# A change to a kernel

A Trainium2 kernel in raw Bass. Each change is traced through the code before it is run; then its result is given, and at the end why.

## The inputs

From the reference program:

~~~python
D_MODEL = 2048
BATCH = 1
SEQ = 256
DEPTH = 2
N_EVEN = (DEPTH + 1) // 2
N_ODD = DEPTH // 2
N_MEM = 256
RMS_EPS = 1e-6
D_FF = 4 * D_MODEL
DN_HEADS = 8
DN_HEAD_DIM = 128
DN_WIDTH = DN_HEADS * DN_HEAD_DIM
DN_CONV = 3
DN_CHUNK = 64
SC_WIDTH = D_MODEL - DN_WIDTH
SC_CONV = 3
EV_IN = 4 * DN_WIDTH + 4 * DN_HEADS + 3 * SC_WIDTH
EV_OUT = DN_WIDTH + SC_WIDTH
DSA_PATTERNS = ((128, 1), (512, 4), (2048, 16))
DSA_GROUPS = len(DSA_PATTERNS)
DSA_HEADS_PER_GROUP = 4
DSA_HEAD_DIM = 128
DSA_HEADS = DSA_GROUPS * DSA_HEADS_PER_GROUP
DSA_QKV = DSA_HEADS * DSA_HEAD_DIM
DSA_OUT = DSA_HEADS_PER_GROUP * DSA_HEAD_DIM
REL_BUCKETS = 32
REL_MAX_DIST = 1024
NEG_INF = -1e30
RW_HEADS = 8
RW_HEAD_DIM = 64
RW_WIDTH = RW_HEADS * RW_HEAD_DIM
RW_DECAY_LORA = 64
RW_AAA_LORA = 64
RW_GATE_LORA = 128
RW_SPLITS = (RW_WIDTH, RW_WIDTH, RW_WIDTH, RW_DECAY_LORA, RW_DECAY_LORA, RW_AAA_LORA, RW_AAA_LORA, RW_GATE_LORA)
RW_IN = sum(RW_SPLITS)
RW_GN_EPS = 64e-5
XA_HEADS = 4
~~~

The reference program's inputs, by name, type and shape:

~~~text
x: float32 [1, 256, 2048]
mem: float32 [1, 256, 2048]
rel_bias: float32 [32, 12]
norm_mix: float32 [2, 2048]
norm_xattn: float32 [2, 2048]
norm_mem: float32 [2, 2048]
norm_ffn: float32 [2, 2048]
xa_wq: float32 [2, 2048, 512]
xa_wk: float32 [2, 2048, 512]
xa_wv: float32 [2, 2048, 512]
xa_wo: float32 [2, 512, 2048]
xa_qn: float32 [2, 128]
xa_kn: float32 [2, 128]
ffn_w1: float32 [2, 2048, 8192]
ffn_w2: float32 [2, 8192, 2048]
ev_w_in: float32 [1, 2048, 7200]
ev_w_out: float32 [1, 2048, 2048]
dn_conv: float32 [1, 3072, 3]
dn_a_log: float32 [1, 2, 8]
dn_dt_bias: float32 [1, 2, 8]
dn_norm: float32 [1, 128]
sc_conv: float32 [1, 1024, 3]
od_w_in: float32 [1, 2048, 6528]
od_w_out: float32 [1, 1024, 2048]
ca_qn: float32 [1, 128]
ca_kn: float32 [1, 128]
rw_mu: float32 [1, 1920]
rw_w0: float32 [1, 2, 512]
rw_w2: float32 [1, 2, 64, 512]
rw_a0: float32 [1, 2, 512]
rw_a2: float32 [1, 2, 64, 512]
rw_g2: float32 [1, 128, 512]
rw_k_k: float32 [1, 512]
rw_k_a: float32 [1, 512]
rw_r_k: float32 [1, 8, 64]
rw_ln_w: float32 [1, 512]
rw_ln_b: float32 [1, 512]
~~~

## The kernel

This version passes the check below. Parts that the changes do not touch are left out, as marked.

~~~python
from contextlib import ExitStack
import concourse.bass as bass
from concourse import mybir
P = 128
D = 2048
S = 256
NT = S // P
KD = D // P
RAW = 4
SPLIT = 4
AHEAD = SPLIT
UNIT = 1024
# ... lines 13 to 21 left out
MULT, ADD, SUB, MAX = ALU.mult, ALU.add, ALU.subtract, ALU.max
DN_H = 8
DN_W = DN_H * P
DSA_G = 3
DSA_HG = 4
DSA_H = DSA_G * DSA_HG
# ... lines 28 to 32 left out
RW_H = 8
RW_N = 64
RW_W = RW_H * RW_N
RW_F = RW_W // P
# ... lines 37 to 52 left out
    at, chunk, unit = {}, 0, 0
    for name, chunks, units in GEMMS:
        at[name] = (chunk, unit)
# ... lines 56 to 58 left out
CONST_COLS = [
# ... lines 60 to 63 left out
PARAM_COLS = [
# ... lines 65 to 72 left out
    at, n = {}, 0
    for name, width in table:
        at[name] = slice(n, n + width)
# ... lines 76 to 79 left out
        self.engine, self.sem, self.n = engine, sem, 0
# ... lines 81 to 84 left out
def build(nc, x_in, mem_in, stream, small, wide, masks, bias_table, rel_bias, bias_line, bias_rows, x_out):
    starts, n_chunks, n_units = gemm_starts()
    C, n_const = columns(CONST_COLS)
    Q, n_param = columns(PARAM_COLS)
    WD, n_wide = columns(WIDE_COLS)
    ctx = ExitStack()
    with ctx:
        def sem(name):
            return ctx.enter_context(nc.semaphore(name))
        at = [1152]
# ... lines 95 to 103 left out
        const = place("const", [P, n_const])
        par = place("par", [P, n_param])
# ... lines 106 to 130 left out
        bank = [ctx.enter_context(nc.psum_tensor(f"bank{i}", [P, 512], F32)) for i in range(8)]
        aux = bank[4:]
# ... lines 133 to 142 left out
        def W(at, *shape):
            return view(work, at, *shape)
        def H(at, *shape):
            return view(hwork, at, *shape)
        def R(at, *shape):
            return view(rwork, at, *shape)
        def M(at, *shape):
            return view(mwork, at, *shape)
# ... lines 151 to 154 left out
        ident = const[:, C["ident"]]
# ... lines 156 to 193 left out
        s_bt_in, s_bias_m, s_bias_s, s_bias_out = (sem(n) for n in ("s_bt_in", "s_bias_m", "s_bias_s", "s_bias_out"))
        s_bias_in = [sem("s_bias_in0"), sem("s_bias_in1")]
        s_bias_line = sem("s_bias_line")
        s_pool_set = sem("s_pool_set")
        s_oss, s_oms0, s_osd0 = (sem(n) for n in ("s_oss", "s_oms0", "s_osd0"))
        s_ok, s_okt, s_okT_a, s_okT_d = (
            sem(n) for n in ("s_ok", "s_okt", "s_okT_a", "s_okT_d"))
        s_ol, s_onm, s_oexp, s_op, s_opt, s_optT, s_opv, s_oyc = (
            sem(n) for n in ("s_ol", "s_onm", "s_oexp", "s_op", "s_opt", "s_optT", "s_opv", "s_oyc"))
        s_tables, s_rw, s_rtanh, s_rwm, s_rlw0, s_lw, s_rgm, s_rgs, s_ram, s_ra, s_rvt, s_rv = (
            sem(n) for n in ("s_tables", "s_rw", "s_rtanh", "s_rwm", "s_rlw0", "s_lw", "s_rgm", "s_rgs", "s_ram", "s_ra", "s_rvt", "s_rv"))
        s_kk0, s_kksq, s_kkm, s_kkms, s_kksd, s_kk, s_kd, s_pr, s_prm, s_bon = (
            sem(n) for n in ("s_kk0", "s_kksq", "s_kkm", "s_kkms", "s_kksd", "s_kk", "s_kd", "s_pr", "s_prm", "s_bon"))
# ... lines 207 to 219 left out
        def wait_chunks_taken(eng, chunk):
            for parity in range(2):
                n = (chunk + 1 - parity) // 2
                if n:
                    eng.wait_ge(s_taken[parity], 2 * n)
# ... lines 225 to 236 left out
        def pe_keep_busy(out, n):
            for _ in range(n):
                nc.tensor.matmul(out[:, 0:256], lhsT=ident, rhs=const[:, 0:256], start=True, stop=True)
# ... lines 240 to 253 left out
        def hi_upto(act, n):
            while next_hi[0] < min(n, n_units):
                write_hi(act, next_hi[0])
                next_hi[0] += 1
        def lo_upto(dve, n):
            while next_lo[0] < min(n, n_units):
                write_lo(dve, next_lo[0])
                next_lo[0] += 1
        class Gemm:
# ... lines 263 to 308 left out
            def column_chunk(self, c, tiles=4, k_ready=None, after_unit=None):
                acc = self.banks(c)
                for i in range(tiles):
                    for j in range(2):
                        n = c * self.per + 2 * i + j
                        w_hi, w_lo = self.unit(n)
                        used = 1
                        if (i, j) == (tiles - 1, 1) and tiles < 4:
                            used += 2 * (4 - tiles)
                            self.unit(n + used - 1)
                        for kk in range(8):
                            k = 8 * j + kk
                            if k_ready and i == 0:
                                k_ready(k)
                            cols = slice(kk * P, (kk + 1) * P)
                            out = acc[i // 2][:, (i % 2) * S:(i % 2 + 1) * S]
                            nc.tensor.matmul(out, lhsT=w_hi[:, cols], rhs=hT_hi[:, k, :], start=k == 0, stop=False)
                            nc.tensor.matmul(out, lhsT=w_hi[:, cols], rhs=hT_lo[:, k, :], start=False, stop=False)
                            m = nc.tensor.matmul(out, lhsT=w_lo[:, cols], rhs=hT_hi[:, k, :], start=False, stop=k == KD - 1)
                        m.then_inc(s_used, used)
                        if after_unit:
                            after_unit(2 * i + j)
        def wide_bank(g, i):
            return bank[2 * (g % 2) + 4 * (i // 2) + i % 2]
        def chunk_done(name, c):
            return starts[name][1] + UNITS_OF[name] * (c + 1)
        def chunk_banks(name, c):
            parity = (starts[name][0] + c) % 2
            return bank[2 * parity:2 * parity + 2], s_taken[parity]
# ... lines 338 to 360 left out
        def pe_norm(pe, name, before=()):
# ... lines 362 to 465 left out
        def pe_hT(pe, name, tiles=KD):
# ... lines 467 to 612 left out
        def pt_out(b):
            t, hp = b // 2, b % 2
            dst = xpT[:, :, 2 * hp:2 * hp + 2, t * P:(t + 1) * P].rearrange("p m i s -> p i m s")
            return dst, aux[b][:, :].rearrange("p (i m s) -> p i m s", i=2, s=P)
        def act_out_cross(act, l, out_name):
# ... lines 618 to 659 left out
            for n, b in enumerate(XB):
                t, hp = b // 2, b % 2
                act.wait_ge(s_xnm, 4 * l + n + 1)
                for i in range(2):
                    j = t * XA_H + 2 * hp + i
                    nc.scalar.activation(xp[:, t, 2 * hp + i, :], aux[b][:, i * S:(i + 1) * S], ACT.Exp,
                                         bias=xa_nm[:, j:j + 1], scale=xa_rq[:, j:j + 1],
                                         accum_out=xa_sum[:, j:j + 1]).then_inc(s_xexp, 1)
# ... lines 668 to 674 left out
            for n, b in enumerate(XB):
# ... lines 676 to 678 left out
                dst, src = pt_out(b)
# ... lines 680 to 695 left out
        def dve_out_cross(dve, l, out_name):
            start = {n: starts[n][1] for n in (out_name, f"mem_k{l}", f"xa_q{l}", f"mem_v{l}")}
            for c in range(4):
                if c == 3 and l == 0:
                    lo_upto(dve, chunk_done(out_name, c) + AHEAD)
                    dve.wait_ge(s_mm, 3)
                    nc.vector.tensor_scalar(mm_ms, mm_ss, 1.0 / D, RMS_EPS, MULT, ADD).then_inc(s_mm, 1)
# ... lines 703 to 756 left out
            for n, b in enumerate(XB):
# ... lines 758 to 760 left out
                dst, src = pt_out(b)
                nc.vector.tensor_copy(dst, src).then_inc(s_xpt_d, 1)
# ... lines 763 to 774 left out
        def dve_add_to_x(dve, name, c):
# ... lines 776 to 778 left out
            for t in range(NT):
                cols = x[:, t, c * 512:(c + 1) * 512]
                nc.vector.tensor_tensor(cols, cols, banks[t][:, :], ADD).then_inc(taken, 1)
# ... lines 782 to 801 left out
        def act_ffn(act, l):
            name = f"ffn{l}"
            hi_upto(act, starts[name][1] + AHEAD)
            def one_turn(turn, last):
                for c in range(FF_CHUNKS):
# ... lines 807 to 812 left out
                    for i in range(4):
                        nc.scalar.activation(relu[:, c % 2, i * S:(i + 1) * S], wide_bank(g, i)[:, S:2 * S],
                                             ACT.Copy).then_inc(s_um, 1)
# ... lines 816 to 819 left out
                    nc.scalar.activation(u_hi[:, 4 * c:4 * c + 4, :].rearrange("p k s -> p (k s)"), relu[:, c % 2],
                                         ACT.Square).then_inc(s_uh, 1)
# ... lines 822 to 828 left out
        def dve_ffn(dve, l):
            name = f"ffn{l}"
            lo_upto(dve, starts[name][1] + AHEAD)
            def one_turn(turn, last):
                for c in range(FF_CHUNKS):
# ... lines 834 to 848 left out
                    for t in range(NT):
                        cols = x[:, t, (c - 4) * 512:(c - 3) * 512]
                        nc.vector.scalar_tensor_tensor(out=cols, in0=banks[t][:, :], scalar=linv[:, t:t + 1], in1=cols,
                                                       op0=MULT, op1=ADD).then_inc(taken, 1)
# ... lines 853 to 932 left out
        def act_inv(act, group, views, between):
            _, Tt, Pm, _, Tf = views
            for level in range(1, LEVELS):
                for d in range(2):
# ... lines 937 to 940 left out
                    nc.scalar.activation(Pm[rows, d], aux[d][rows, 0:4 * HALF].rearrange("p (m n) -> p m n", n=HALF),
                                         ACT.Copy).then_inc(iv_ps, 1)
# ... lines 943 to 1008 left out
        def stat(at, n=32):
# ... lines 1010 to 1018 left out
        FIRST = (0, 1)
# ... lines 1020 to 1026 left out
        def act_rows_hi(act):
            act.wait_ge(s_head_pe, 2)
            nc.scalar.activation(rowsT.rearrange("p d s -> p (d s)"), aux[2][:, :], ACT.Copy).then_inc(s_head_act, 1)
        def dve_rows_lo(dve):
            dst = rowsT.rearrange("p d s -> p (d s)")[32:64]
            dve.wait_ge(s_head_act, 3)
            nc.vector.tensor_tensor(dst, aux[2][32:64, :], f32(dst), SUB).then_inc(s_head_dve, 1)
# ... lines 1034 to 1133 left out
        def pe_delta_pre(pe, hp, d, piece):
# ... lines 1135 to 1143 left out
            if hp == 1 and piece == "kk":
                wait_chunks_taken(pe, after("ev_sc"))
# ... lines 1146 to 1210 left out
        def take_turned(act, dst, first):
            act.wait_ge(s_kvt, first + 4)
            for b in range(4):
                out = dst.rearrange("p t (h e) -> p t h e", e=P)[:, :, 2 * b:2 * b + 2, :]
                nc.scalar.activation(out, aux[b][:, :].rearrange("p (t h e) -> p t h e", t=NT, e=P),
                                     ACT.Copy).then_inc(s_kv_a, 1)
        def act_even(act):
            nc.scalar.activation(ab_hi[:, :], par[:, Q["ab_w"]], ACT.Copy).then_inc(s_abw, 1)
            nc.scalar.activation(eye_r[:, :], ident, ACT.Copy)
            nc.scalar.activation(neg_r.rearrange("p d n -> p (d n)"), const[:, C["neg"]], ACT.Copy)
            nc.scalar.activation(pick[:, :], const[:, C["pick"]], ACT.Copy).then_inc(s_head_act, 1)
            def gates():
# ... lines 1223 to 1227 left out
                nc.scalar.activation(soft, soft, ACT.Ln, bias=1.0).then_inc(s_sp, 1)
            def silu(c):
                act.wait_ge(s_cv, c + 1)
                dst = (dn_qT, dn_kT, dn_vT)[c // 2][:, 4 * (c % 2):4 * (c % 2) + 4, :]
                nc.scalar.activation(dst, conv[c % 2], ACT.Silu).then_inc(s_silu, 1)
            for c in range(6):
# ... lines 1234 to 1240 left out
                for b in range(2):
                    nc.scalar.activation(stage[c % 2][:, 2 * b:2 * b + 2, 1:S + 1],
                                         banks[b][:, :].rearrange("p (h s) -> p h s", s=S), ACT.Copy).then_inc(taken, 1)
# ... lines 1244 to 1255 left out
            def take_cgate(c):
# ... lines 1257 to 1260 left out
                for b in range(2):
                    nc.scalar.activation(cgate[:, 2 * b:2 * b + 2, :], banks[b][:, :].rearrange("p (h s) -> p h s", s=S),
                                         ACT.Copy).then_inc(taken, 1)
            def square_turned(act):
                for b in range(4):
                    act.wait_ge(s_kvt, 9 + b)
                    for t in range(NT):
                        for i in range(2):
                            h = 2 * b + i
                            m = nc.scalar.activation(q_sq[:, t, h], aux[b][:, (2 * t + i) * P:(2 * t + i + 1) * P], ACT.Square,
                                                     accum_out=dn_ms[:, t, h:h + 1])
# ... lines 1272 to 1279 left out
            nc.scalar.activation(ecum, cum, ACT.Exp).then_inc(s_head_act, 1)
# ... lines 1281 to 1283 left out
            nc.scalar.activation(dn_sd, dn_ms, ACT.Sqrt).then_inc(s_head_act, 1)
# ... lines 1285 to 1307 left out
            for b in range(4):
                nc.scalar.activation(hT_hi[:, SC_TILE[b]:SC_TILE[b] + 2, :], yscT[:, 2 * b:2 * b + 2, :], ACT.Copy).then_inc(s_ysp, 1)
            act.wait_ge(s_oms, 1)
            nc.scalar.activation(o_sd, o_ms, ACT.Sqrt).then_inc(s_osd, 1)
            hi_upto(act, starts["ev_out"][1] + AHEAD + 2)
            act.wait_ge(s_o, 4)
            for b in range(4):
                act.wait_ge(s_yt, b + 1)
                nc.scalar.activation(hT_hi[:, DN_TILE[b]:DN_TILE[b] + 2, :], aux[b][:, :].rearrange("p (h s) -> p h s", s=S),
                                     ACT.Copy).then_inc(s_ysp, 1)
            act_out_cross(act, 0, "ev_out")
        def act_delta_pre(act, hp, d):
# ... lines 1320 to 1322 left out
            for m, t, j in each_of(hp, d):
                i_ = nc.scalar.activation(Dm[:, d, m], pre_banks(hp, d)["mask"][:, m * P:(m + 1) * P], ACT.Exp,
                                          bias=ncum[:, t, j:j + 1])
# ... lines 1326 to 1328 left out
            src = pre_banks(hp, d)["cum"][:, :].rearrange("p (i t s) -> p i t s", t=NT, s=P)[:, :, 1 - FIRST[d], :]
            nc.scalar.activation(eg[:, d], src, ACT.Exp).then_inc(s_eg, 1)
# ... lines 1331 to 1333 left out
        def act_delta_tail(act, hp, steps):
            for step in steps:
                ready, src, dst, done = ((s_vn1, 0, vn1, s_vn1s), (s_S, 1, S1, s_Ss), (s_vn2, 1, vn2, s_vn2s))[step]
                act.wait_ge(ready, hp + 1)
                nc.scalar.activation(dst.rearrange("p d i e -> p (d i) e"), four(bank[src]), ACT.Copy).then_inc(done, 1)
# ... lines 1339 to 1353 left out
        def dve_even(dve):
# ... lines 1355 to 1359 left out
            nc.vector.tensor_tensor(ab_lo[:, :], par[:, Q["ab_w"]], f32(ab_hi[:, :]), SUB).then_inc(s_abw, 1)
# ... lines 1361 to 1389 left out
            wait_chunks_taken(dve, after("ev_gate"))
# ... lines 1391 to 1425 left out
            nc.vector.tensor_scalar(dn_ms, dn_ms, 1e-6, None, ADD).then_inc(s_dsq, 1)
# ... lines 1427 to 1476 left out
            nc.vector.tensor_scalar(o_ms, o_ss, 1.0 / P, RMS_EPS, MULT, ADD).then_inc(s_oms, 1)
# ... lines 1478 to 1528 left out
        def pool_delta_values(pool, hp):
            if hp:
                pool.wait_ge(s_o, hp)
            for d in range(2):
                t1, t2 = FIRST[d], 1 - FIRST[d]
                root = slice(8 + 2 * hp, 10 + 2 * hp)
                for dst, src, w in ((vb1, dn_v[:, t1], dn_sd[:, t1, root]), (vb2, dn_v[:, t2], dn_sd[:, t2, root]),
                                    (kd1, dn_k[:, t1], per_dir(kds, t1, d, hp))):
                    v = src[:, 2 * hp * P:(2 * hp + 2) * P].rearrange("p (i e) -> p i e", e=P)
                    m = nc.gpsimd.tensor_tensor(dst[:, d], v, lanes(w, P), MULT)
# ... lines 1539 to 1548 left out
        def pool_even(pool):
            pool_delta_masks(pool, 0)
            for hp in range(DN_GROUPS):
                for level in range(2, MASKS):
                    if hp == 0 and level == 4:
                        wait_chunks_taken(pool, after("ev_sc"))
# ... lines 1555 to 1574 left out
        rel = st[0:NB, 112:112 + DSA_H]
# ... lines 1576 to 1579 left out
            for g in range(DSA_G):
                nc.tensor.matmul(bank[g + 1][0:DSA_HG, :], lhsT=rel[:, g * DSA_HG:(g + 1) * DSA_HG],
                                 rhs=btab[:, g, :], start=True, stop=True).then_inc(s_bias_m, 1)
        def act_bias(act):
            act.dma_start(rel[0:N_BUCKETS], rel_bias).then_inc(s_bt_in, 16)
            act.dma_start(btab, bias_table.rearrange("b (g n) -> b g n", g=DSA_G)).then_inc(s_bt_in, 16)
        def act_bias_out(act):
            for g in range(DSA_G):
                act.wait_ge(s_bias_m, g + 1)
                nc.scalar.activation(brow[:, g, :], bank[g + 1][0:DSA_HG, :], ACT.Copy).then_inc(s_bias_s, 1)
            act.wait_ge(s_bias_s, DSA_G)
            act.dma_start(bias_line.rearrange("(g h) n -> h g n", g=DSA_G), brow).then_inc(s_bias_line, 16)
# ... lines 1592 to 1606 stand in the diff
        def pe_window(pe):
            pe_hT(pe, "mix1")
            q, k, v = (Gemm(pe, n) for n in ("od_q", "od_k", "od_v"))
            def ssq(c):
                taken_of(pe, "od_q", c)
                for t in range(NT):
                    for i in range(4):
                        at = t * DSA_H + 4 * c + i
                        m = nc.tensor.matmul(aux[0][:, at:at + 1], lhsT=oq_sq[:, c % 2, i, t * P:(t + 1) * P],
                                             rhs=ones_col, start=True, stop=True)
                m.then_inc(s_oss, 1)
            q.column_chunk(0)
            q.column_chunk(1)
            ssq(0)
            q.column_chunk(2)
            ssq(1)
            k.row_chunk(0, hT_tile)
            ssq(2)
            k.row_chunk(1, hT_tile)
            k.row_chunk(2, hT_tile)
# ... lines 1627 to 1651 stand in the diff
                for g in range(DSA_G):
                    h = g * DSA_HG + hg
# ... lines 1654 to 1669 stand in the diff
                pe.wait_ge(s_optT, n + 1)
                if n >= 2:
                    pe.wait_ge(s_oyc, n - 1)
                for g in range(DSA_G):
                    for mt in range(NT):
                        h = g * DSA_HG + hg
                        m = nc.tensor.matmul(bank[p][:, 0:P], lhsT=ov[:, mt, h * P:(h + 1) * P],
# ... lines 1677 to 1682 stand in the diff
                pe.wait_ge(s_op, n + 1)
                if n:
                    pe.wait_ge(s_optT, n)
                for g in range(DSA_G):
                    for mt in range(NT):
                        j = 2 * g + mt
                        m = nc.tensor.transpose(bank[2 + j // 4][:, (j % 4) * P:(j % 4 + 1) * P],
                                                osc[n % 3][:, g, mt * P:(mt + 1) * P], ident)
                m.then_inc(s_opt, 1)
                if n:
                    mix(n - 1)
            mix(len(ITEMS) - 1)
        def act_window(act):
            act.wait_ge(s_gqk, 2)
            for c in range(3):
                banks, taken = chunk_banks("od_q", c)
                hi_upto(act, chunk_done("od_q", c) + AHEAD)
                act.wait_ge(s_used, chunk_done("od_q", c))
                if c == 2:
                    act.wait_ge(s_oss, 1)
                for b in range(2):
                    v = banks[b][:, :].rearrange("p (h s) -> p h s", s=S)
                    nc.scalar.activation(oq_sq[:, c % 2, 2 * b:2 * b + 2, :], v, ACT.Square)
                    nc.scalar.activation(oq[:, 4 * c + 2 * b:4 * c + 2 * b + 2, :], v, ACT.Copy, scale=gca).then_inc(taken, 1)
            for name, dst in (("od_k", ok), ("od_v", ov)):
                for c in range(3):
                    take_row_chunk(act, name, c, lambda t: dst[:, t, c * 512:(c + 1) * 512])
                    if name == "od_v" and c == 0:
                        act.wait_ge(s_oms0, 2)
# ... lines 1712 to 1721 stand in the diff
                for b in range(2):
# ... lines 1723 to 1751 stand in the diff
                nc.scalar.activation(oPT[:, p, 0:4, :], four(bank[2]), ACT.Copy)
                nc.scalar.activation(oPT[:, p, 4:6, :], bank[3][:, 0:256].rearrange("p (m s) -> p m s", s=P),
# ... lines 1754 to 1759 stand in the diff
            nc.vector.tensor_tensor(gca, par[:, Q["ca_qn"]], par[:, Q["ca_kn"]], MULT).then_inc(s_gqk, 1)
            nc.vector.tensor_scalar(mid_w, par[:, Q["rw_mu"]], -1.0, 1.0, MULT, ADD)
            nc.vector.tensor_scalar(side_w, par[:, Q["rw_mu"]], 0.5, None, MULT)
            nc.vector.tensor_scalar(one_ka, par[:, Q["rw_ka"]], -1.0, 1.0, MULT, ADD)
            for s_ in rstage:
                nc.vector.memset(s_[:, :, 0:1], 0.0)
                m = nc.vector.memset(s_[:, :, S + 1:S + 2], 0.0)
            m.then_inc(s_rw, 1)
            for c in range(3):
                lo_upto(dve, chunk_done("od_q", c) + AHEAD)
            for c in range(3):
                lo_upto(dve, chunk_done("od_k", c) + AHEAD)
                taken_of(dve, "od_k", c)
                dve_step(nc.vector.tensor_tensor(ok_sq, ok[:, :, c * 512:(c + 1) * 512], ok[:, :, c * 512:(c + 1) * 512], MULT))
                for t in range(NT):
                    m = nc.vector.reduce_sum(kss[:, t * DSA_H + 4 * c:t * DSA_H + 4 * c + 4],
                                             ok_sq[:, t, :].rearrange("p (h e) -> p h e", e=P), AX_X)
                dve_step(m)
            dve.wait_ge(s_oss, 3)
            nc.vector.tensor_scalar(oms, aux[0][:, 0:24], 1.0 / P, RMS_EPS, MULT, ADD).then_inc(s_oms0, 1)
            nc.vector.tensor_scalar(kms, kss, 1.0 / P, RMS_EPS, MULT, ADD).then_inc(s_oms0, 1)
            lo_upto(dve, chunk_done("od_v", 0) + AHEAD)
            dve.wait_ge(s_osd0, 1)
            dve_step(nc.vector.reciprocal(orq0, osd))
            dve_step(nc.vector.tensor_scalar(orq, orq0, HEAD_SCALE, None, MULT))
            dve_step(nc.vector.reciprocal(krs, ksd))
            kv = ok.rearrange("p t (h e) -> p (t h) e", e=P)
            nc.vector.tensor_tensor(kv, kv, lanes(krs, P), MULT).then_inc(s_ok, 1)
# ... lines 1788 to 1805 stand in the diff
                dve.wait_ge(s_ol, n + 1)
                dve.wait_ge(s_bias_in[t], 16)
                if n >= 3:
                    dve.wait_ge(s_opt, n - 2)
# ... lines 1810 to 1827 stand in the diff
                dve.wait_ge(s_oexp, n + 1)
                dve_step(nc.vector.reciprocal(ors[:, p:p + 1], osum[:, p:p + 1]))
                v = osc[n % 3].rearrange("p g m -> p (g m)")
                nc.vector.tensor_scalar(v, v, ors[:, p:p + 1], None, MULT).then_inc(s_op, 1)
                if n + 2 < len(ITEMS):
                    scores(n + 2)
        rT, krT, vrT, wagT = W(9216, RW_F, S), W(10240, RW_F, S), W(11264, RW_F, S), W(12288, 3, S)
        rstage = [W(13056 + 1032 * i, 4, S + 2) for i in range(2)]
        ln_wb = W(17664, 2, RW_W)
        kk0T, ksqT = (R(1024 * i, RW_F, S) for i in range(2))
        kn_wide = R(2048, NT * RW_H, RW_N)
        kn_ms, kn_sd, kn_r = (st[:, 496 + 16 * i:512 + 16 * i] for i in range(3))
        kkT, rv, lw, gout = W(0, RW_F, S), W(1024, NT, RW_W), W(2048, NT, 2, RW_W), W(4096, NT, RW_W)
        kdT, aT = W(5120, 2, RW_F, S), W(7168, 2, RW_F, S)
        wide_w = R(4096, 2560)
        w2, a2, g2, w0 = (wide_w[:, WD[n]] for n in ("w2", "a2", "g2", "w0"))
        rpr = W(16640, RW_F, S)
        MAT = [V(0, 2, 4, 4, P) for V in (R, H)]
        RA = [V(4096, 2, NT, 2, P) for V in (R, H)]
        btl, ktl = ([V(at, 2, NT, P) for V in (R, H)] for at in (5120, 5632))
        rw_Tt = [R(6144, 2, 4, P), W(11264, 2, 4, P)]
        Fx, BK = H(6144, 2, NT, 3, P), H(7680, 2, 2, P)
# ... lines 1850 to 1863 left out
        def pe_rwkv(pe):
            pe.wait_ge(s_oyc, len(ITEMS))
            pe.wait_ge(s_tables, 48)
            pe.wait_ge(s_rtanh, 1)
            for d in range(2):
                for t in range(NT):
                    nc.tensor.matmul(bank[4 + 2 * d + t][:, :], lhsT=wagT[64 * d:64 * d + 64, 0, t * P:(t + 1) * P],
                                     rhs=w2[64 * d:64 * d + 64, :], start=True, stop=True).then_inc(s_rwm, 1)
            pe.wait_ge(s_kkms, 2)
            for b in range(2):
                for i in range(2):
                    for t in range(NT):
                        at, f = slice((2 * i + t) * P, (2 * i + t + 1) * P), 2 * b + i
                        lengths = kn_wide[:, t * RW_H + 2 * f:t * RW_H + 2 * f + 2, :].rearrange("p h e -> p (h e)")
                        m = nc.tensor.matmul(bank[2 + b][:, at], lhsT=lengths, rhs=ident, start=True, stop=True)
                m.then_inc(s_kkm, 1)
            def learning_rates(fp):
                for d in range(2):
                    for i in range(2):
                        f = 2 * fp + i
                        m = nc.tensor.matmul(bank[d][:, i * S:(i + 1) * S],
                                             lhsT=a2[64 * d:64 * d + 64, f * P:(f + 1) * P],
                                             rhs=wagT[64 * d:64 * d + 64, 1, :], start=True, stop=True)
# ... lines 1887 to 1932 left out
            pe_out_cross(pe, 1, "od_out", 8, hT_tile, lambda k: pe.wait_ge(s_yT, 9 + k // 2),
# ... lines 1934 to 2041 left out
        def act_rwkv(act):
            def learning_rates(f):
                for d in range(2):
                    act.wait_ge(s_ram, 2 * (f // 2) + d + 1)
                    j = Q["rw_a0"].start + 4 * d + f
                    src = bank[d][:, (f % 2) * S:(f % 2 + 1) * S]
                    nc.scalar.activation(aT[:, d, f, :], src, ACT.Sigmoid, bias=par[:, j:j + 1]).then_inc(s_ra, 1)
            learning_rates(0)
            learning_rates(1)
            for d in range(2):
                act.wait_ge(s_rlw0, 2 * d + 2)
                nc.scalar.activation(lw[:, :, d], lw[:, :, d], ACT.Sigmoid).then_inc(s_lw, 1)
            for f in range(2, RW_F):
                learning_rates(f)
            for t in range(NT):
                act.wait_ge(s_rgm, t + 1)
                nc.scalar.activation(gout[:, t, :], bank[2 + t][:, :], ACT.Copy).then_inc(s_rgs, 1)
# ... lines 2059 to 2062 left out
            for f in range(RW_F):
                def between(slot):
# ... lines 2065 to 2072 left out
                    if f + 1 == RW_F and slot == 7:
                        act.wait_ge(s_o, 4 + RW_F - 1)
                        hi_upto(act, starts["od_out"][1] + AHEAD)
                    if f + 1 == RW_F and slot == 10:
                        act.wait_ge(s_oms, RW_F)
                        nc.scalar.activation(norm_of(gsd, 0, 3), norm_of(gms, 0, 3), ACT.Sqrt).then_inc(s_osd, 1)
# ... lines 2079 to 2081 left out
            act.wait_ge(s_o, 4 + RW_F)
            for b in range(2):
                nc.scalar.activation(hT_hi[:, 2 * b:2 * b + 2, :], ycT[:, 2 * b:2 * b + 2, :], ACT.Copy).then_inc(s_ysp, 1)
            for b in range(2):
                if b:
                    act.wait_ge(s_oms, RW_F + 1)
                    nc.scalar.activation(norm_of(gsd, 3, 1), norm_of(gms, 3, 1), ACT.Sqrt).then_inc(s_osd, 1)
                act.wait_ge(s_yt, b + 5)
                nc.scalar.activation(hT_hi[:, 4 + 2 * b:6 + 2 * b, :], aux[b][:, :].rearrange("p (h s) -> p h s", s=S),
                                     ACT.Copy).then_inc(s_ysp, 1)
            act_out_cross(act, 1, "od_out")
        def act_rwkv_pre(act, f, d):
# ... lines 2094 to 2096 left out
            nc.scalar.activation(Fx[:, d, :, 2, :], v[:, :, 0, :], ACT.Exp, scale=KAPPA).then_inc(s_rF, 1)
# ... lines 2098 to 2100 left out
        def act_rwkv_tail(act, f, step):
            c4 = lambda v: v.rearrange("p d i e -> p (d i e)")
            if step == 0:
                act.wait_ge(s_rbt, f + 1)
                nc.scalar.activation(BK.rearrange("p d k c -> p (d k) c"), four(bank[0]), ACT.Copy).then_inc(s_rBK, 1)
            elif step == 1:
                act.wait_ge(s_rz1, f + 1)
                nc.scalar.activation(c4(Z1), bank[1][:, 0:256], ACT.Copy).then_inc(s_rz1s, 1)
            else:
                ready, src, dst, scale, done = ((s_vn1, 1, U1, -1.0, s_vn1s), (s_kS, 1, Z2, 1.0, s_R),
                                                (s_vn2, 0, U2, -1.0, s_vn2s))[step - 2]
                act.wait_ge(ready, f + 5)
                nc.scalar.activation(c4(dst), bank[src][:, 0:256], ACT.Copy, scale=scale).then_inc(done, 1)
        def dve_shift(dve, src, dst, tile0, n):
            for i in range(n):
                m = nc.vector.tensor_scalar(dst[:, i], src[:, i, 1:S + 1], mid_w[:, tile0 + i:tile0 + i + 1], None, MULT)
            dve_step(m)
            for at in (0, 2):
                for i in range(n):
                    m = nc.vector.scalar_tensor_tensor(out=dst[:, i], in0=src[:, i, at:at + S],
                                                       scalar=side_w[:, tile0 + i:tile0 + i + 1], in1=dst[:, i],
                                                       op0=MULT, op1=ADD)
                if at == 0:
                    dve_step(m)
            m.then_inc(s_rw, 1)
        def dve_rwkv(dve):
            dve.wait_ge(s_oyc, len(ITEMS))
            dve.wait_ge(s_tables, 48)
            w0v = w0.rearrange("p (d n) -> p d n", d=2)
            for d in range(2):
                for t in range(NT):
                    dve.wait_ge(s_rwm, 2 * d + t + 1)
                    nc.vector.tensor_tensor(lw[:, t, d, :], bank[4 + 2 * d + t][:, :], w0v[:, d], ADD).then_inc(s_rlw0, 1)
            for b in range(2):
                dve.wait_ge(s_kkm, b + 2)
# ... lines 2136 to 2204 left out
        def dve_rwkv_bonus(dve, step):
            if step == 0:
                dve.wait_ge(s_kd, RW_F)
# ... lines 2208 to 2216 left out
        def dve_rwkv_pre(dve, f, d):
            dve.wait_ge(s_rF, 2 * f + d + 1)
            nc.vector.tensor_tensor(RA[f % 2][:, d, :, 0, :], f_cols(kkT, f), Fx[:, d, :, 1, :], MULT)
            nc.vector.tensor_tensor(RA[f % 2][:, d, :, 1, :], f_cols(rT, f), Fx[:, d, :, 0, :], MULT).then_inc(s_rRA, 1)
# ... lines 2221 to 2251 left out
        def dve_rwkv_variance(dve, f):
# ... lines 2253 to 2255 left out
            nc.vector.tensor_scalar(norm_of(gms, f, 1), norm_of(gvar, f, 1), 1.0 / RW_N, GN_EPS, MULT, ADD).then_inc(s_oms, 1)
# ... lines 2257 to 2262 left out
        def dve_rwkv_norm(dve, f, n, root):
# ... lines 2264 to 2269 left out
            nc.vector.tensor_tensor(Ytok[:, :, own], Ytok[:, :, own], y_add[:, :, own], ADD).then_inc(s_y, 1)
# ... lines 2271 to 2283 left out
        def pool_norm_weights(pool, step):
            row = lambda j: ln_wb[:, j].unsqueeze(1).broadcast_to([P, NT, RW_W])
            if step == 0:
# ... lines 2287 to 2289 left out
                pool.wait_ge(s_tables, 48)
# ... lines 2291 to 2331 left out
        def after(name):
            return starts[name][0] + dict((n, c) for n, c, _ in GEMMS)[name]
        @block.tensor
        def _(pe):
# ... lines 2336 to 2340 left out
            pe.wait_ge(s_tables, 16)
# ... lines 2342 to 2348 left out
        def _(act):
# ... lines 2350 to 2356 left out
            act.wait_ge(s_tables, 16)
# ... lines 2358 to 2360 left out
            wait_chunks_taken(act, after("ffn0"))
# ... lines 2362 to 2365 left out
        def _(dve):
            dve.wait_ge(s_x_in, 16)
            def first_tables():
                nc.vector.tensor_tensor(gqk, par[:, Q["xa_qn"]], par[:, Q["xa_kn"]], MULT).then_inc(s_gqk, 1)
                lo_upto(dve, 2)
            dve_norm(dve, "mix0", 0, first_tables)
            dve.wait_ge(s_tables, 16)
# ... lines 2373 to 2375 left out
            wait_chunks_taken(dve, after("ffn0"))
# ... lines 2377 to 2380 left out
        def _(pool):
            nc.gpsimd.memset(rel[N_BUCKETS:NB], NEG).then_inc(s_pool_set, 1)
            pool.wait_ge(s_load, 32)
            pool.wait_ge(s_tables, 16)
# ... lines 2385 to 2389 left out
    at, n = columns(CONST_COLS)
# ... lines 2391 to 2425 left out
def kernel(**inputs):
# ... lines 2427 to 2432 left out
    rw = a["od_w_in"][0][:, 3 * DSA_H * P:]
# ... lines 2434 to 2464 left out
        elif name in ("ev_qkv", "ev_sc", "od_q", "od_rw", "xa_q0", "xa_q1"):
# ... lines 2466 to 2470 left out
    tiles = lambda v: np.ascontiguousarray(v.reshape(-1, P).T)
    rows = lambda v: np.broadcast_to(v.reshape(1, -1), (P, v.size))
    at, n = columns(PARAM_COLS)
# ... lines 2474 to 2487 left out
    small[:, at["rw_kk"]], small[:, at["rw_ka"]] = tiles(a["rw_k_k"][0]), tiles(a["rw_k_a"][0])
    small[:, at["rw_rk"]] = tiles(a["rw_r_k"][0])
    at, n = columns(WIDE_COLS)
    wide = np.zeros((P, n), np.float32)
# ... lines 2492 to 2506 left out
    scratch = nc.dram_tensor("bias_rows", (DSA_H, P, 512), F32, kind="Internal").ap()
# ... lines 2508 to 2510 left out
~~~

## The check

Each version is built for the chip and then run in the instruction-level simulator with its race detector on. The run must end, and the outputs must be finite and agree with the reference within bounds. A version can fail by a data race, a semaphore race, a deadlock, NaN or inf, wrong values, a read of memory that it has not written, or a refusal by the build. The simulator fills memory that was never written with NaN and refuses most reads of bytes that still belong to an earlier tile.

## Change 1, to the kernel above

~~~diff
--- before.py
+++ after.py
@@ -1592,15 +1592,16 @@
         oq, ok, ov = W(0, DSA_H, S), W(3072, NT, DSA_H * P), W(6144, NT, DSA_H * P)
         oq_sq = W(15120, 2, 4, S)
         ok_sq = W(17168, NT, 512)
-        okT = W(13056, DSA_H, S)
+        okT = M(1024, DSA_H, S)
         osc = [W(16128, DSA_G, S), W(16896, DSA_G, S), R(6656, DSA_G, S)]
-        bias, oPT = H(0, NT, DSA_H, S), H(6144, 2, 6, P)
+        bias, oPT = (W(3072, DSA_H, S), H(3072, DSA_H, S)), H(6144, 2, 6, P)
         ycT = mem_kT[0][:, :, :]
         ost = lambda i: st[:, 128 + 24 * i:152 + 24 * i]
         oms, osd, orq0, orq, kss, kms, ksd, krs = (ost(i) for i in range(8))
         omx, onm, osum, ors = (st[:, 320 + 2 * i:322 + 2 * i] for i in range(4))
         gca = st[:, 328:329]
         ITEMS = [(hg, t) for t in range(NT) for hg in range(DSA_HG)]
+        LENGTHS_AT = 3
         def taken_of(eng, name, c):
             g = starts[name][0] + c
             eng.wait_ge(s_taken[g % 2], 2 * (g // 2 + 1))
@@ -1627,25 +1628,16 @@
             for c in range(3):
                 v.row_chunk(c, hT_tile)
             rw = Gemm(pe, "od_rw")
-            for c in range(4):
-                rw.column_chunk(c, tiles=3 if c == 3 else 4)
-            pe.wait_ge(s_ok, 1)
-            pe.wait_ge(s_oms0, 1)
-            for b in range(6):
-                if b == 4:
-                    taken_of(pe, "od_rw", 2)
-                    pe_keep_busy(chunk_banks("od_rw", 2)[0][0], 9)
-                if b >= 4:
-                    pe.wait_ge((s_okT_a, s_okT_d)[b % 2], (b - 4) // 2 + 1)
-                for i in range(2):
-                    for t in range(NT):
-                        h = 2 * b + i
-                        m = nc.tensor.transpose(aux[b % 4][:, (2 * i + t) * P:(2 * i + t + 1) * P],
-                                                ok[:, t, h * P:(h + 1) * P], ident)
-                m.then_inc(s_okt, 1)
-            pe.wait_ge(s_okT_a, 3)
-            pe.wait_ge(s_okT_d, 3)
-            wait_chunks_taken(pe, after("od_rw"))
+            def turn_keys(batches):
+                for b in batches:
+                    if b >= 4:
+                        pe.wait_ge((s_okT_a, s_okT_d)[b % 2], (b - 4) // 2 + 1)
+                    for i in range(2):
+                        for t in range(NT):
+                            h = 2 * b + i
+                            m = nc.tensor.transpose(aux[b % 4][:, (2 * i + t) * P:(2 * i + t + 1) * P],
+                                                    ok[:, t, h * P:(h + 1) * P], ident)
+                    m.then_inc(s_okt, 1)
             def scores(n):
                 hg, t = ITEMS[n]
                 p = n % 2
@@ -1654,16 +1646,29 @@
                     m = nc.tensor.matmul(aux[2 * p + g // 2][:, (g % 2) * S:(g % 2 + 1) * S],
                                          lhsT=oq[:, h, t * P:(t + 1) * P], rhs=okT[:, h, :], start=True, stop=True)
                 m.then_inc(s_ol, 1)
-            scores(0)
-            scores(1)
-            pe.wait_ge(s_kksq, 1)
-            for t in range(NT):
-                for f in range(RW_F):
-                    m = nc.tensor.matmul(bank[2][:, t * RW_H + 2 * f:t * RW_H + 2 * f + 2],
-                                         lhsT=ksqT[:, f, t * P:(t + 1) * P], rhs=const[:, C["half_cols"]],
-                                         start=True, stop=True)
-            m.then_inc(s_kkm, 1)
-            pe.wait_ge(s_kkms, 1)
+            def lengths():
+                pe.wait_ge(s_kksq, 1)
+                for t in range(NT):
+                    for f in range(RW_F):
+                        at = S + t * RW_H + 2 * f
+                        m = nc.tensor.matmul(bank[3][:, at:at + 2], lhsT=ksqT[:, f, t * P:(t + 1) * P],
+                                             rhs=const[:, C["half_cols"]], start=True, stop=True)
+                m.then_inc(s_kkm, 1)
+            def in_rwkv(c, u):
+                if (c, u) == (0, 1):
+                    pe.wait_ge(s_ok, 1)
+                    pe.wait_ge(s_oms0, 1)
+                    turn_keys(range(4))
+                elif (c, u) == (0, 6):
+                    turn_keys(range(4, 6))
+                elif (c, u) == (3, 1):
+                    pe.wait_ge(s_okT_a, 3)
+                    pe.wait_ge(s_okT_d, 3)
+                    scores(0)
+                    scores(1)
+            for c in range(4):
+                rw.column_chunk(c, tiles=3 if c == 3 else 4, after_unit=lambda u, c=c: in_rwkv(c, u))
+            wait_chunks_taken(pe, after("od_rw"))
             def mix(n):
                 hg, t = ITEMS[n]
                 p = n % 2
@@ -1677,6 +1682,8 @@
                                              rhs=oPT[:, p, 2 * g + mt, :], start=g + mt == 0, stop=g + mt == 3)
                 m.then_inc(s_opv, 1)
             for n, (hg, t) in enumerate(ITEMS):
+                if n == LENGTHS_AT:
+                    lengths()
                 if n + 2 < len(ITEMS):
                     pe.wait_ge(s_onm, n + 1)
                     scores(n + 2)
@@ -1712,10 +1719,33 @@
                         nc.scalar.activation(osd, oms, ACT.Sqrt)
                         nc.scalar.activation(ksd, kms, ACT.Sqrt).then_inc(s_osd0, 1)
             act.dma_start(ln_wb.rearrange("p a n -> p (a n)"), wide[:, 2560:3584]).then_inc(s_tables, 16)
+            def load_bias(t):
+                act.wait_ge(s_bias_out, 16)
+                src = bass.AP(bias_rows.tensor, S - 1 - P * t, [[511, P], [P * 512, DSA_H], [1, S]])
+                act.dma_start(bias[t], src).then_inc(s_bias_in[t], 16)
+            def take_keys(b):
+                act.wait_ge(s_okt, b + 1)
+                nc.scalar.activation(okT[:, 2 * b:2 * b + 2, :], aux[b % 4][:, :].rearrange("p (h s) -> p h s", s=S),
+                                     ACT.Copy).then_inc(s_okT_a, 1)
+            def exps(n):
+                p = n % 2
+                act.wait_ge(s_onm, n + 1)
+                v = osc[n % 3].rearrange("p g m -> p (g m)")
+                nc.scalar.activation(v, v, ACT.Exp, bias=onm[:, p:p + 1], accum_out=osum[:, p:p + 1]).then_inc(s_oexp, 1)
             act.wait_ge(s_rw, 1)
             for c in range(4):
                 banks, taken = chunk_banks("od_rw", c)
+                if c == 0:
+                    hi_upto(act, starts["od_rw"][1] + 2 + AHEAD)
+                    take_keys(0)
+                    take_keys(2)
+                elif c == 1:
+                    take_keys(4)
+                    act.wait_ge(s_okt, 6)
+                    load_bias(0)
                 hi_upto(act, min(chunk_done("od_rw", c) + AHEAD, starts["od_out"][1]))
+                if c == 3:
+                    exps(0)
                 act.wait_ge(s_used, chunk_done("od_rw", c))
                 if c >= 2:
                     act.wait_ge(s_rw, c)
@@ -1723,29 +1753,8 @@
                     n = 1 if (c, b) == (3, 1) else 2
                     nc.scalar.activation(rstage[c % 2][:, 2 * b:2 * b + n, 1:S + 1],
                                          banks[b][:, 0:n * S].rearrange("p (h s) -> p h s", s=S), ACT.Copy).then_inc(taken, 1)
-            act.wait_ge(s_bias_out, 16)
-            for t in range(NT):
-                src = bass.AP(bias_rows.tensor, S - 1 - P * t, [[511, P], [P * 512, DSA_H], [1, S]])
-                act.dma_start(bias[:, t], src).then_inc(s_bias_in[t], 16)
-            act.dma_start(wide_w, wide[:, 0:2560]).then_inc(s_tables, 16)
-            act.wait_ge(s_rw, 5)
-            nc.scalar.activation(wagT[:, 0, :], wagT[:, 0, :], ACT.Tanh)
-            nc.scalar.activation(wagT[:, 2, :], wagT[:, 2, :], ACT.Sigmoid).then_inc(s_rtanh, 1)
-            for b in range(0, 6, 2):
-                act.wait_ge(s_okt, b + 1)
-                nc.scalar.activation(okT[:, 2 * b:2 * b + 2, :], aux[b % 4][:, :].rearrange("p (h s) -> p h s", s=S),
-                                     ACT.Copy).then_inc(s_okT_a, 1)
-            act.wait_ge(s_kk0, 1)
-            nc.scalar.activation(ksqT, kk0T, ACT.Square).then_inc(s_kksq, 1)
-            def exps(n):
-                p = n % 2
-                act.wait_ge(s_onm, n + 1)
-                v = osc[n % 3].rearrange("p g m -> p (g m)")
-                nc.scalar.activation(v, v, ACT.Exp, bias=onm[:, p:p + 1], accum_out=osum[:, p:p + 1]).then_inc(s_oexp, 1)
-            act.wait_ge(s_kkms, 1)
-            nc.scalar.activation(kn_sd, kn_ms, ACT.Sqrt).then_inc(s_kksd, 1)
-            exps(0)
             exps(1)
+            load_bias(1)
             for n, (hg, t) in enumerate(ITEMS):
                 p = n % 2
                 act.wait_ge(s_opt, n + 1)
@@ -1754,6 +1763,18 @@
                                      ACT.Copy).then_inc(s_optT, 1)
                 if n + 2 < len(ITEMS):
                     exps(n + 2)
+                if n == 1:
+                    act.dma_start(wide_w, wide[:, 0:2560]).then_inc(s_tables, 16)
+                elif n == LENGTHS_AT - 1:
+                    act.wait_ge(s_kk0, 1)
+                    nc.scalar.activation(ksqT, kk0T, ACT.Square).then_inc(s_kksq, 1)
+                elif n == LENGTHS_AT:
+                    act.wait_ge(s_kkms, 1)
+                    nc.scalar.activation(kn_sd, kn_ms, ACT.Sqrt).then_inc(s_kksd, 1)
+                elif n == 6:
+                    act.wait_ge(s_rw, 5)
+                    nc.scalar.activation(wagT[:, 0, :], wagT[:, 0, :], ACT.Tanh)
+                    nc.scalar.activation(wagT[:, 2, :], wagT[:, 2, :], ACT.Sigmoid).then_inc(s_rtanh, 1)
                 act.wait_ge(s_opv, n + 1)
                 nc.scalar.activation(ycT[:, hg, t * P:(t + 1) * P], bank[p][:, 0:P], ACT.Copy).then_inc(s_oyc, 1)
         def dve_window(dve):
@@ -1788,18 +1809,12 @@
             for c in range(1, 3):
                 lo_upto(dve, chunk_done("od_v", c) + AHEAD)
             dve.wait_ge(s_rw, 1)
-            for c, dst in enumerate((rT, krT, vrT, wagT)):
-                lo_upto(dve, min(chunk_done("od_rw", c) + AHEAD, starts["od_out"][1]))
-                taken_of(dve, "od_rw", c)
-                dve_shift(dve, rstage[c % 2], dst, 4 * c, 3 if c == 3 else 4)
-            for f in range(RW_F):
-                j = Q["rw_kk"].start + f
-                m = nc.vector.tensor_scalar(kk0T[:, f, :], krT[:, f, :], par[:, j:j + 1], None, MULT)
-            m.then_inc(s_kk0, 1)
-            dve.wait_ge(s_rw, 5)
-            for b in range(1, 6, 2):
+            def take_keys(b):
                 dve.wait_ge(s_okt, b + 1)
                 nc.vector.tensor_copy(okT[:, 2 * b:2 * b + 2, :], aux[b % 4][:, :].rearrange("p (h s) -> p h s", s=S)).then_inc(s_okT_d, 1)
+            def shifted(c):
+                taken_of(dve, "od_rw", c)
+                dve_shift(dve, rstage[c % 2], (rT, krT, vrT, wagT)[c], 4 * c, 3 if c == 3 else 4)
             def scores(n):
                 hg, t = ITEMS[n]
                 p, own = n % 2, osc[n % 3]
@@ -1810,18 +1825,36 @@
                 for g in range(DSA_G):
                     h = g * DSA_HG + hg
                     m = nc.vector.scalar_tensor_tensor(out=own[:, g, :], in0=aux[2 * p + g // 2][:, (g % 2) * S:(g % 2 + 1) * S],
-                                                       scalar=orq[:, t * DSA_H + h:t * DSA_H + h + 1], in1=bias[:, t, h, :],
+                                                       scalar=orq[:, t * DSA_H + h:t * DSA_H + h + 1], in1=bias[t][:, h, :],
                                                        op0=MULT, op1=ADD)
                 dve_step(m)
                 dve_step(nc.vector.reduce_max(omx[:, p:p + 1], own.rearrange("p g m -> p (g m)"), AX_X))
                 nc.vector.tensor_scalar(onm[:, p:p + 1], omx[:, p:p + 1], -1.0, None, MULT).then_inc(s_onm, 1)
+            lo_upto(dve, starts["od_rw"][1] + 3 + AHEAD)
+            take_keys(1)
+            take_keys(3)
+            lo_upto(dve, chunk_done("od_rw", 0) + AHEAD)
+            shifted(0)
+            take_keys(5)
+            for c in (1, 2):
+                lo_upto(dve, chunk_done("od_rw", c) + AHEAD)
+                shifted(c)
+            lo_upto(dve, min(chunk_done("od_rw", 3) + AHEAD, starts["od_out"][1]))
             scores(0)
-            dve.wait_ge(s_kkm, 1)
-            nc.vector.tensor_scalar(kn_ms, bank[2][:, 0:16], 1e-6, None, ADD).then_inc(s_kkms, 1)
             scores(1)
             for n, (hg, t) in enumerate(ITEMS):
                 p = n % 2
                 if n == 2:
+                    shifted(3)
+                    for f in range(RW_F):
+                        j = Q["rw_kk"].start + f
+                        m = nc.vector.tensor_scalar(kk0T[:, f, :], krT[:, f, :], par[:, j:j + 1], None, MULT)
+                    m.then_inc(s_kk0, 1)
+                    dve.wait_ge(s_rw, 5)
+                elif n == LENGTHS_AT + 1:
+                    dve.wait_ge(s_kkm, 1)
+                    nc.vector.tensor_scalar(kn_ms, bank[3][:, S:S + 16], 1e-6, None, ADD).then_inc(s_kkms, 1)
+                elif n == LENGTHS_AT + 2:
                     dve.wait_ge(s_kksd, 1)
                     dve_step(nc.vector.reciprocal(kn_r, kn_sd))
                     nc.vector.tensor_copy(kn_wide, kn_r.unsqueeze(2).broadcast_to([P, NT * RW_H, RW_N])).then_inc(s_kkms, 1)
~~~

### Trace

1. Hunks in order.
   - Buffers: `okT` moves from W(13056) to M(1024). `bias` becomes W(3072) for t=0 and H(3072) for t=1. `LENGTHS_AT = 3`.
   - PE: `turn_keys` and the first two `scores` move into `od_rw` through `after_unit`. `lengths` moves from bank[2][0:16] to bank[3][256:272] and loses its `pe.wait_ge(s_kkms, 1)`.
   - PE loop: `lengths()` at n == 3.
   - ACT: `take_keys`, `load_bias(0)` and `exps(0)` move into the rw loop. The wide load, Square, Sqrt and Tanh move to items 1, 2, 3 and 6.
   - DVE: `take_keys`, `shifted`, `scores`, kk0T, kn_ms and kn_r are re-placed.

2. Sizes. `okT` is 12*256 = 3072 floats, M 1024..4096. What else lives in mwork, and its size, are in left-out lines. `bias[0]` is W 3072..6144, exactly `ok`. `bias[1]` is H 3072..6144, inside the old bias range. `oPT` stays at H 6144..7680. `rstage` (W 13056..15120) no longer overlaps `okT`, which is what allows keys to be taken while rstage is live.

3. Does the bias[0] load overwrite `ok` too early? ACT issues it after `act.wait_ge(s_okt, 6)`, so all six transpose batches have read `ok`. PE passed `pe.wait_ge(s_ok, 1)` before them, so the DVE write is ordered as well. The producer behind `s_bias_out` is left out.

4. Does the bias[1] load hit hT in use? It follows the ACT wait `s_used >= chunk_done("od_rw", 3)`, and `exps(1)` after that. The last GEMM read is complete. It is needed at n=4 (ITEMS 0..3 have t=0), guarded by `s_bias_in[1]`.

5. Deadlock in chunk 0, units counted from the od_rw start. ACT writes hi up to 6, which needs two units used. PE uses two, then waits for `s_ok` and `s_oms0`. DVE signals both before any rw work, and ACT's `s_osd0` came at od_v chunk 0. PE turns batches 0..3 (`s_okt`=4). ACT takes 0 and 2. DVE writes lo up to 7 (three used; hi and lo of unit 2 exist), then takes 1 and 3. At (0,6) PE has used 7 units; batch 4 needs `s_okT_a`>=1 and batch 5 needs `s_okT_d`>=1, both available. ACT takes 4 in c=1 and DVE takes 5 after `shifted(0)`. No cycle.

6. Chunks 2 and 3. ACT c=2 waits `s_rw`>=2 (after shifted(0)) and c=3 waits >=3 (after shifted(1)). At (3,1), 26 units used, PE waits for both `s_okT` at 3 and runs scores 0 and 1 into aux[0..3], all emptied. DVE lo up to 32 needs 28 used, which PE reaches without ACT's `exps(0)`. `exps(0)` needs `s_onm`=1, from DVE scores(0), which needs `s_ol` and bias_in[0]. The final `unit(31)` needs hi and lo 31, both issued before `exps(0)` and `scores(0)`. It proceeds.

7. Late items. DVE n=2 runs shifted(3) (`s_rw`=5) and kk0T. ACT n=2 passes exps(4), for which PE scores(5-1)=scores(4) was issued at PE n=2, then squares and raises `s_kksq`. PE n=3 runs lengths and raises `s_kkm`=1. DVE n=4 reads it and raises `s_kkms`=1. ACT n=3 runs Sqrt, DVE n=5 the reciprocal. No wait points backward.

8. Does the PE write of lengths collide with ACT's bank[3] copy of item 2? ACT queues that copy before the Square whose increment PE awaits, and the ACT queue is strict FIFO; the increment comes from a later instruction. PE transposes(2) precede in PE order. That side closes.

9. Does the DVE read of lengths collide? The read is `tensor_scalar(kn_ms, bank[3][:, S:S + 16], ...)` at DVE n=4, after `s_kkm`>=1. PE at n=3 goes on after lengths: scores(5), `s_op`>=4, `s_optT`>=3, then six transposes, where j=4,5 write bank[3][:, 0:256]. `s_op`=4 is raised by DVE at n=3, before its scores(5) and so before the kn_ms read. Nothing makes PE wait for `s_kkms`.

10. Does something make DVE wait for PE instead? Before the read DVE ran scores(5), whose waits are `s_ol`>=6 (PE scores(5), issued before transposes(3)), bias_in[1], and `s_opt`>=3 (transposes of item 2). `s_opt`=4 is not required. The wait `s_oexp`>=5 comes after the read, and exps(4) is at ACT n=2 anyway. So the read is unordered with PE's transposes(3) into bank[3].

11. The same holds for ACT: at n=3 it waits `s_opt`>=4 and reads `bank[3][:, 0:256]`; DVE has no `s_optT` wait. Columns are disjoint (0..255 against 256..271), but all 128 partitions of one bank are touched. The Trainium skill's PSUM page says two engines on one bank and quadrant collide even at disjoint columns, read against read included. PE's next transposes(4) need `s_op`=5, after the read, so only item 3 is exposed.

12. Is overlap realistic? After `s_ol`=6 DVE does three 256-column operations from PSUM, a 768-wide maximum and a negate, a little over 2 us. PE does six transposes and ACT copies 512 then 256 columns in about the same time. The windows can meet. The previous version's PE stood at `pe.wait_ge(s_kkms, 1)`, which excluded this.

13. Rest. `wide_w` R 4096..6656 is clear of osc[2] at R 6656. `s_tables` still reaches 48 over ordered waits. kk0T, ksqT and kn_wide are disjoint in R. `s_kkm` continues to 2 and 3. Operands are legal: one PSUM input per DVE operation.

14. Weighing. Waits make progress and SBUF reuse closes wherever printed; mwork stays unseen. The one place left open is bank[3]: the DVE read of lengths against item 3's transposes and ACT copy, with no ordering in either direction. A bank-level check would report it; a byte-level one would not. The forecast is a PSUM bank conflict.

Verdict before the run: it fails with a data race (chance of passing: 42 in 100).

### Result

The version failed with a data race.

~~~text
PsumBankConflict: PSUM bank conflict (core 0): DVE READ(bank3) and the earlier Activation READ(bank3) both use PSUM bank 3, partitions 0-31, and nothing orders them: the earlier instruction is Activation instruction #1042 and engine DVE is only synchronized with Activation instructions through #1039.
Prior Instruction I-13868 : ACT Activation out=[dt.float32@hwork_66_set+7424:[[8192, 128], [1, 256]]] in=[dt.float32@bank3_set:[[512, 128], [1, 256]], 0, 1, 0] func=ActivationFunctionType.Copy  update:S[s_optT]++1
Current Instruction I-16967 : DVE TensorScalarPtr wait:S[s_kkm]>=1 out=[dt.float32@st_57_set+496:[[768, 128], [1, 16]]] in=[dt.float32@bank3_set+256:[[512, 128], [1, 16]], 0.000001] op0=AluOpType.add reverse0=False op1=AluOpType.bypass reverse1=False apply_transpose=False is_tensor_scalar_addr=False is_scalar_tensor_tensor=False is_tensor_tensor_scan=False negate_second_output=False  update:S[s_kkms]++1
~~~

## Trying a fix

Step 11 found it, with step 9's missing wait: Activation #1042 is item 3's copy of `bank[3][:, 0:256]` into `oPT` (+7424, p = 1); the DVE read at +256 is `kn_ms`, ordered only through #1039. PE must wait for `s_kkms` before item 3's transposes, ordering both later accesses.

~~~diff
--- before.py
+++ after.py
@@ -1688,4 +1688,6 @@
                     pe.wait_ge(s_onm, n + 1)
                     scores(n + 2)
+                if n == LENGTHS_AT:
+                    pe.wait_ge(s_kkms, 1)
                 pe.wait_ge(s_op, n + 1)
                 if n:
~~~

The read now precedes transposes(3), whose `s_opt` releases the ACT copy. No cycle appears: before the read DVE needs `s_ol` of 6, raised before the new wait, `s_opt` of 3 and `s_kkm` of 1, both earlier in PE order. The later `s_kkms` increment follows the counted one on DVE. The remaining risk is a second fault in later items or in left-out users of the moved buffers, which seems smaller than the evidence for this repair. Chance of passing: 85 in 100.

The patched version passed the check.

The pass confirms that PE's wait before item 3's transposes orders both bank[3] accesses; that #1042 is item 3's copy follows from the printed waits: item 1's copy comes before the Square that PE awaits before `lengths()`, and the copies of item 5 and later follow transposes that need `s_op` of 6 or more, raised after the read. It cures the fault; it was run in the simulator, not on a chip. It gives up the overlap of the read with these transposes. "PE must wait" is too strong: by the printed waits the read could instead move to the start of DVE item 3, ahead of `s_op` = 4, which was not run.

## Why change 1 failed

The rule comes from the message and the Trainium skill's PSUM page: two engines on one bank and quadrant need an order, even for two reads of disjoint columns. In the earlier kernel `pe.wait_ge(s_kkms, 1)` stood before the item loop and kept PE, and so ACT, back until DVE had read the lengths. On a chip an overlap raises PSUM_COLLISION and can return wrong data.

The trace in hindsight. Steps 9 to 11 decided it, and their waits hold as traced. The result settles step 14's doubt whether the check works by bank or by byte: it reports disjoint columns of one bank. The message names the ACT copy and leaves the unordered PE write against the DVE read unreported; the patched version orders both. Step 12's claim that PE and ACT take "about the same time" is an estimate, not run. Step 2 left the rest of mwork to omitted lines, step 3 the producer behind `s_bias_out`, and step 5's unit counts rest on the omitted bodies of `write_hi` and `write_lo`. The patched version keeps those placements and passed.

To carry over. When a small result is moved into spare columns of a PSUM bank in a pipelined loop and the writer's wait for its reader is dropped, list every access that another engine makes to the same quadrants (32 partitions each) of that bank, and find the waits that order each before or after the read, disjoint columns and plain reads included.
